# A change to a kernel

A Trainium2 kernel in Tile. Each change is traced through the code before it is run; then its result is given, and at the end why.

## The inputs

From the reference program:

~~~python
D_MODEL = 1024
BATCH = 1
SEQ = 512
DEPTH = 2
HEAD_DIM = 64
MIX_WIDTH = D_MODEL
N_HEADS_DIL = (MIX_WIDTH // 2) // HEAD_DIM
DIL_CONFIGS = ((128, 1), (512, 4), (2048, 16))
N_HEADS_MLA = (MIX_WIDTH // 2) // HEAD_DIM
MLA_NOPE = HEAD_DIM
MLA_ROPE = HEAD_DIM // 2
MLA_V = HEAD_DIM
Q_LORA = D_MODEL // 4
KV_LORA = D_MODEL // 8
D_FF = 4 * D_MODEL
ROPE_THETA = 10000.0
EPS = 1e-6
Q_BLOCK = 128
NEG_INF = -1e30
IN_SPLITS = (N_HEADS_DIL * HEAD_DIM, N_HEADS_DIL * HEAD_DIM, N_HEADS_DIL * HEAD_DIM, Q_LORA, KV_LORA, MLA_ROPE)
W_IN_COLS = sum(IN_SPLITS)
kernel_name = 'hybrid_dilated_mla_adaln_encoder'
_drawn_inputs = setup_inputs
def setup_inputs(seed: int = 0) -> dict:
    key = jax.random.key(seed)
    k = jax.random.split(key, 21)
    Ld = DEPTH
    f32 = jnp.float32
    def nrm(i, shape, fan_in, mult=1.0):
        return jax.random.normal(k[i], shape, f32) * (mult * fan_in ** -0.5)
    def gain(i, shape):
        return 1.0 + 0.02 * jax.random.normal(k[i], shape, f32)
    x = jax.random.normal(k[0], (BATCH, SEQ, D_MODEL), f32)
    c = jax.random.normal(k[1], (BATCH, D_MODEL), f32)
    offs = jax.random.randint(k[2], (BATCH, 1), 0, 1024, dtype=jnp.int32)
    positions = jnp.arange(SEQ, dtype=jnp.int32)[None, :] + offs
    return {
        'x': x,
        'c': c,
        'positions': positions,
        'w_mod': nrm(3, (Ld, D_MODEL, 6 * D_MODEL), D_MODEL, 0.5),
        'b_mod': 0.01 * jax.random.normal(k[4], (Ld, 6 * D_MODEL), f32),
        'g_norm_mix': gain(5, (Ld, D_MODEL)),
        'w_in': nrm(6, (Ld, D_MODEL, W_IN_COLS), D_MODEL),
        'g_q_dil': gain(7, (Ld, HEAD_DIM)),
        'g_k_dil': gain(8, (Ld, HEAD_DIM)),
        'g_cq': gain(9, (Ld, Q_LORA)),
        'w_q_up': nrm(10, (Ld, Q_LORA, N_HEADS_MLA * (MLA_NOPE + MLA_ROPE)), Q_LORA),
        'g_ckv': gain(11, (Ld, KV_LORA)),
        'w_kv_up': nrm(12, (Ld, KV_LORA, N_HEADS_MLA * (MLA_NOPE + MLA_V)), KV_LORA),
        'g_q_nope': gain(13, (Ld, MLA_NOPE)),
        'g_q_rope': gain(14, (Ld, MLA_ROPE)),
        'g_k_nope': gain(15, (Ld, MLA_NOPE)),
        'g_k_rope': gain(16, (Ld, MLA_ROPE)),
        'w_out': nrm(17, (Ld, MIX_WIDTH, D_MODEL), MIX_WIDTH),
        'g_norm_mlp': gain(18, (Ld, D_MODEL)),
        'w_mlp_in': nrm(19, (Ld, D_MODEL, D_FF), D_MODEL),
        'w_mlp_out': nrm(20, (Ld, D_FF, D_MODEL), D_FF),
    }
def setup_inputs(seed=0):
    import zlib
    import numpy as np
    out = dict(_drawn_inputs(seed))
    spreads = {}
    factors = {'g_norm_mix': 8.0,
     'g_q_dil': 8.0,
     'g_k_dil': 8.0,
     'g_cq': 8.0,
     'g_ckv': 8.0,
     'g_q_nope': 8.0,
     'g_q_rope': 8.0,
     'g_k_nope': 8.0,
     'g_k_rope': 8.0,
     'g_norm_mlp': 4.457}
    for name, (base, spread) in spreads.items():
        noise = np.random.default_rng([zlib.crc32(name.encode()), seed]).standard_normal(out[name].shape)
        drawn = base * np.exp(spread * noise) if base else spread * noise
        out[name] = jnp.asarray(drawn.astype(out[name].dtype))
    for name, factor in factors.items():
        out[name] = (out[name] * factor).astype(out[name].dtype)
    return out
~~~

## The kernel

This version passes the check below. Parts that the changes do not touch are left out, as marked.

~~~python
import math
from contextlib import ExitStack
import numpy as np
import concourse.bass as bass
import concourse.tile as tile
from concourse import mybir
from concourse._compat import with_exitstack
F32 = mybir.dt.float32
F32R = mybir.dt.float32r
I32 = mybir.dt.int32
AF = mybir.ActivationFunctionType
OP = mybir.AluOpType
AX = mybir.AxisListType
L = 2
D = 1024
S = 512
H = 8
EPS = 1e-6
NQ, NR = 64, 32
W_C = 416
CFGS = ((128, 1), (512, 4), (2048, 16))
SLOPES = [2.0 ** (-8.0 * (h + 1) / H) for h in range(H)]
C_BMOD, C_GMIX, C_GMLP, C_GQD, C_GKD, C_GCQ, C_GCKV, C_GQN, C_GKN, N_COL = 0, 48, 56, 64, 65, 66, 68, 69, 70, 71
@with_exitstack
def trunk(ctx: ExitStack, tc: tile.TileContext, a):
    nc = tc.nc
    V, A, G, T, SY = nc.vector, nc.scalar, nc.gpsimd, nc.tensor, nc.sync
    const = ctx.enter_context(tc.tile_pool(name="const", bufs=1))
    pool = ctx.enter_context(tc.tile_pool(name="pool", bufs=1))
    psum = ctx.enter_context(tc.tile_pool(name="psum", bufs=1, space=bass.MemoryType.PSUM))
    dram = ctx.enter_context(tc.tile_pool(name="dram", bufs=1, space=bass.MemoryType.DRAM))
    uid = [0]
# ... lines 33 to 43 stand in the diff
        return pool.tile([128, n], F32, tag="st", bufs=BUFS["st"], name=nm(name))
    def ps(tag, shape=(128, 512)):
        return psum.tile(list(shape), F32, tag=tag, bufs=BUFS[tag], name=nm(tag))
    def f(ap):
        return ap.bitcast(F32)
    def rot(i):
        return const.tile([128, 4, 2, 16], F32, tag=f"rot{i}", name=nm("rot"))
    def col(n, name):
        return const.tile([128, n], F32, name=nm(name))
    posc = const.tile([128, 4], I32, name="posc")
    SY.dma_start(posc, a["pos"].rearrange("(t p) -> p t", p=128))
    cs = col(8, "cs")
    SY.dma_start(cs, a["c"].rearrange("(p k) -> p k", k=8))
    inv = col(16, "inv")
    SY.dma_start(inv, bass.AP(tensor=a["inv"].tensor, offset=a["inv"].offset, ap=[[0, 128], [1, 16]]))
    pf = col(4, "pf")
    V.tensor_copy(pf, posc)
    ang = const.tile([128, 4, 16], F32, name="ang")
    for t in range(4):
        V.tensor_scalar(ang[:, t], inv, pf[:, t:t + 1], None, op0=OP.mult)
    kf = const.tile([128, 4, 16], F32, name="kf")
    V.tensor_scalar(kf, ang, 1.0 / (2 * math.pi), 12582912.0, op0=OP.mult, op1=OP.add)
    V.tensor_scalar(kf, kf, 12582912.0, None, op0=OP.subtract)
# ... lines 67 to 69 left out
    for cc in (c1, c2, c3):
        V.scalar_tensor_tensor(ang, kf, -cc, ang, op0=OP.mult, op1=OP.add)
# ... lines 72 to 74 left out
    V.tensor_scalar(kf, kf, -1.0, math.pi / 2, op0=OP.mult, op1=OP.add)
    sin = const.tile([128, 4, 16], F32, name="sin")
    cos = const.tile([128, 4, 16], F32, name="cos")
    A.activation(sin, ang, AF.Sin)
    A.activation(cos, kf, AF.Sin)
    pre = A.preload_act_table_set("natural_log_exp_and_others")
    tc.keep_in_program_order(pre)
    ctx.enter_context(tc.issue_after(pre.ins))
    e = small(8)
    A.activation(e, cs, AF.Exp, scale=-1.0)
    V.tensor_scalar(e, e, 1.0, None, op0=OP.add)
    V.reciprocal(e, e)
    V.tensor_tensor(cs, cs, e, op=OP.mult)
    csd = dram.tile([128, 8], F32, name="csd")
    SY.dma_start(csd, cs)
    cb = const.tile([128, D], F32, name="cb")
    csr = csd.rearrange("p k -> (p k)")
    SY.dma_start(cb, bass.AP(tensor=csr.tensor, offset=csr.offset, ap=[[0, 128], [1, D]]))
    modc = [col(48, f"mod{l}") for l in range(L)]
    cols = [col(N_COL, f"cols{l}") for l in range(L)]
# ... lines 95 to 101 stand in the diff
        V.tensor_tensor(modc[l][:, i0:i1], modc[l][:, i0:i1], cols[l][:, C_BMOD + i0:C_BMOD + i1], op=OP.add)
    amix = [col(8, f"am{l}") for l in range(L)]
    amlp = [col(8, f"al{l}") for l in range(L)]
    def mod_norm(l, second, early=False):
        b0 = 24 * second
        for i in range(16):
            mod_block(l, b0 + i, early)
        mod_done(l, b0, b0 + 16)
        dst = (amlp if second else amix)[l]
        g0 = C_GMLP if second else C_GMIX
        V.scalar_tensor_tensor(dst, modc[l][:, b0 + 8:b0 + 16], 1.0, cols[l][:, g0:g0 + 8],
                               op0=OP.add, op1=OP.mult)
    def mod_gate(l, second):
        b0 = 24 * second + 16
        for i in range(8):
            mod_block(l, b0 + i)
        mod_done(l, b0, b0 + 8)
    xT = [const.tile([128, S], F32, name=f"x{j}") for j in range(8)]
    for j in range(8):
        SY.dma_start(xT[j], a["xT"][j])
    ident = const.tile([128, 128], F32, name="ident")
    ones = const.tile([128, 128], F32, name="ones")
    SY.dma_start(ident, a["ident"])
    V.memset(ones, 1.0)
    mod_norm(0, 0, True)
    def rsqrt_tiny(v, n):
        y, t = small(n), small(n)
        A.activation(t, v, AF.Ln)
        A.activation(y, t, AF.Exp, scale=-0.5)
        V.tensor_tensor(t, v, y, op=OP.mult)
        V.scalar_tensor_tensor(t, t, -0.5, y, op0=OP.mult, op1=OP.mult)
        V.scalar_tensor_tensor(y, t, 1.5, y, op0=OP.add, op1=OP.mult)
        return y
    def load_split(src, n, shape=None, hi_eng=None, lo_eng=None):
        raw = pool.tile([128, 1024], F32, tag="raw", bufs=BUFS["raw"], name=nm("raw"))[:, :n]
        hi = pool.tile([128, 1024], F32R, tag="wh", bufs=BUFS["wh"], name=nm("wh"))[:, :n]
        lo = pool.tile([128, 1024], F32R, tag="wl", bufs=BUFS["wl"], name=nm("wl"))[:, :n]
        SY.dma_start(raw, src)
        A.activation(hi, raw, AF.Copy)
        (lo_eng or G).tensor_tensor(lo, raw, f(hi), op=OP.subtract)
        return hi, lo
    def mm3(out, sh, sl, mh, ml, first, last):
        T.matmul(out, sh, mh, start=first, stop=False)
        T.matmul(out, sl, mh, start=False, stop=False)
# ... lines 146 to 152 stand in the diff
            else:
                sq = s2([128, 256])
                A.activation(sq, xT[j][:, hf], AF.Square)
# ... lines 156 to 162 stand in the diff
        V.tensor_tensor(t, v, y, op=OP.mult)
# ... lines 164 to 170 stand in the diff
            V.scalar_tensor_tensor(lo, u, b_[:, j:j + 1], f(hi), op0=OP.add, op1=OP.subtract)
# ... lines 172 to 197 stand in the diff
            V.scalar_tensor_tensor(d, d, -1.0, d, op0=OP.mult, op1=OP.max)
            for h in range(8):
# ... lines 200 to 244 stand in the diff
    for l in range(L):
# ... lines 246 to 341 stand in the diff
            C = rot(2 * is_k)
            Sn = rot(2 * is_k + 1)
            ga = g[:, 0:16].rearrange("p (o d) -> p o d", o=1).to_broadcast([128, 4, 16])
            gb = g[:, 16:32].rearrange("p (o d) -> p o d", o=1).to_broadcast([128, 4, 16])
            V.tensor_tensor(C[:, :, 0], cos, ga, op=OP.mult)
            V.tensor_tensor(C[:, :, 1], cos, gb, op=OP.mult)
            V.tensor_tensor(Sn[:, :, 0], sin, gb, op=OP.mult)
# ... lines 349 to 476 stand in the diff
        for hf in HALF:
            for j in range(8):
                wh, wl = wo[j // 2]
                p = ps("mm")[:, :256]
                for k in range(4):
                    mm3(p, wh[:, j % 2, k], wl[:, j % 2, k], OT[4 + k][:, 0, hf], OT[4 + k][:, 1, hf], k == 0, k == 3)
                add_x(j, hf, p, gt1)
            norm(hf, amlp[l], modc[l][:, 24:32], h2h, h2l)
        mod_gate(l, 1)
        gt2 = modc[l][:, 40:48]
        if l + 1 < L:
            mod_norm(l + 1, 0)
# ... lines 489 to 495 stand in the diff
            V.tensor_tensor(r2[:, 1, hf], q, f(r2[:, 0, hf]), op=OP.subtract)
        def w1_tile(i):
            return tuple(t.rearrange("p (k m) -> p k m", k=8) for t in load_split(a["w1"][l, i], 1024))
        R2 = {}
        def mlp1(i, hf, w):
            n = hf.stop - hf.start
            p = ps("mm")[:, :n]
            for k in range(8):
                mm3(p, w[0][:, k], w[1][:, k], hx(h2h, k, hf.start, hf.stop), hx(h2l, k, hf.start, hf.stop), k == 0, k == 7)
            mlp1_post(p, hf, R2[i])
        FULL = slice(0, S)
# ... lines 507 to 513 stand in the diff
                    for i in range(4):
                        mlp1(i, hf, ws[i])
                rest = range(4, 8)
            else:
                rest = rng
            for i in rest:
                mlp1(i, FULL, w1_tile(i))
            if grp[1] - grp[0] == 8:
                for j in range(8):
                    w = tuple(t.rearrange("p (k m) -> p k m", k=8) for t in load_split(a["w2a"][l, grp[0] // 8, j], 1024))
                    p = ps("mm")
                    for k in range(8):
                        r2 = R2[grp[0] + k]
                        mm3(p, w[0][:, k], w[1][:, k], r2[:, 0], r2[:, 1], k == 0, k == 7)
                    add_x(j, FULL, p, gt2)
            else:
                gi = (grp[0] - 24) // 4
                ws = []
                for hf in ((FULL,) if gi == 0 else HALF):
                    n = hf.stop - hf.start
                    for j in range(8):
                        if j % 2 == 0 and len(ws) < 4:
                            ws.append(tuple(t.rearrange("p (j k m) -> p j k m", j=2, k=4)
                                            for t in load_split(a["w2b"][l, gi, j // 2], 1024)))
                        w = ws[j // 2]
                        p = ps("mm")[:, :n]
                        for k in range(4):
                            r2 = R2[grp[0] + k]
                            mm3(p, w[0][:, j % 2, k], w[1][:, j % 2, k], r2[:, 0, hf], r2[:, 1, hf], k == 0, k == 3)
                        add_x(j, hf, p, gt2)
                        if gi == 1 and l == L - 1:
                            SY.dma_start(a["out"][j][:, hf], xT[j][:, hf])
                    if gi == 1 and l + 1 < L:
                        norm(hf, amix[l + 1], modc[l + 1][:, 0:8], hh, hl)
def _layout(i):
    g = {k: np.ascontiguousarray(np.asarray(v)) for k, v in i.items()}
    ct = np.ascontiguousarray
    f32 = np.float32
    r = {}
    r["xT"] = ct(g["x"][0].T).reshape(8, 128, S)
    r["c"] = g["c"][0]
    r["pos"] = g["positions"][0]
    r["wmod"] = ct(g["w_mod"].transpose(0, 2, 1)).reshape(L, 48, 128, D)
    def cols(v):
        return v.reshape(L, -1, 128).transpose(0, 2, 1)
    def pad(v):
        return np.concatenate([v, np.zeros((L, 128 - v.shape[1]), f32)], 1)[:, :, None]
    def twice(v):
        return np.concatenate([v, v], 1)[:, :, None]
    r["cols"] = ct(np.concatenate([
# ... lines 564 to 573 stand in the diff
    w2 = g["w_mlp_out"]
    r["w2a"] = ct(w2[:, :3072].reshape(L, 3, 8, 128, 8, 128).transpose(0, 1, 4, 3, 2, 5)).reshape(L, 3, 8, 128, 1024)
    r["w2b"] = ct(w2[:, 3072:].reshape(L, 2, 4, 128, 4, 2, 128).transpose(0, 1, 4, 3, 5, 2, 6)).reshape(L, 2, 4, 128, 1024)
    r["ident"] = np.eye(128, dtype=f32)
    rel = np.abs(np.arange(S)[:, None] - np.arange(S)[None, :])
    n = sum(((rel % d == 0) & (rel // d <= wd // (2 * d))).astype(int) for wd, d in CFGS)
    r["lnc"] = np.where(n > 0, -np.log(np.maximum(n, 1)), 1e30).astype(f32).reshape(4, 128, S)
    r["inv"] = (np.float32(10000.0) ** (-np.arange(16, dtype=f32) / np.float32(16))).astype(f32)
    return r
def kernel(**inputs):
# ... lines 584 to 587 left out
    for name, v in _layout(inputs).items():
        arrays[f"in_{name}_dram"] = v
        aps[name] = nc.dram_tensor(f"in_{name}_dram", v.shape, mybir.dt.from_np(v.dtype), kind="ExternalInput").ap()
    aps["out"] = nc.dram_tensor("out_0_dram", (8, 128, S), F32, kind="ExternalOutput").ap()
# ... lines 592 to 594 left out
    return np.ascontiguousarray(r.results[0]["out_0_dram"].reshape(D, S).T)[None]
~~~

## The check

Each version is built for the chip and then run in the instruction-level simulator with its race detector on. The run must end, and the outputs must be finite and agree with the reference within bounds. A version can fail by a data race, a semaphore race, a deadlock, NaN or inf, wrong values, a read of memory that it has not written, or a refusal by the build. The simulator fills memory that was never written with NaN and refuses most reads of bytes that still belong to an earlier tile. Tile gives a tile its slot at its first write; tiles of one tag take their slots in the order in which the code first writes them, while other ready work may be reordered; a deadlock over slots is found when the kernel is built.

## Change 1, to the kernel above

~~~diff
--- before.py
+++ after.py
@@ -33,11 +33,9 @@
     def nm(p):
         uid[0] += 1
         return f"{p}{uid[0]}"
-    BUFS = dict(h=8, raw=2, wm=1, wh=4, wl=4, z=20, s=3, P=3, b=2, o=1, n=4, u=2, mm=4, sc=2, tr=2, st=12)
-    def z(shape, dt=F32, name="z"):
-        return pool.tile(shape, dt, tag="z", bufs=BUFS["z"], name=nm(name))
-    def ht(shape, dt=F32R, name="h"):
-        return pool.tile(shape, dt, tag="h", bufs=BUFS["h"], name=nm(name))
+    BUFS = dict(h=8, qk=8, ot=8, pt=4, zz=3, raw=2, wh=4, wl=4, P=3, b=2, s=2, o=1, st=12, mm=4, sc=2, tr=2)
+    def t4(tag, shape, dt=F32R):
+        return pool.tile(list(shape), dt, tag=tag, bufs=BUFS[tag], name=nm(tag))
     def s2(shape=(128, 512), dt=F32, tag="s"):
         return pool.tile(list(shape), dt, tag=tag, bufs=BUFS[tag], name=nm(tag))
     def small(n, name="t"):
@@ -95,7 +93,7 @@
     for l in range(L):
         SY.dma_start(cols[l], a["cols"][l])
     def mod_block(l, i, early=False):
-        w = z([128, D], F32, "wm") if early else s2([128, D], tag="wm")
+        w = t4(("qk", "ot")[i % 2] if early else "zz", [128, D], F32)
         SY.dma_start(w, a["wmod"][l, i])
         V.scalar_tensor_tensor(w, w, 1.0, cb, op0=OP.mult, op1=OP.mult, accum_out=modc[l][:, i:i + 1])
     def mod_done(l, i0, i1):
@@ -146,7 +144,8 @@
         T.matmul(out, sh, ml, start=False, stop=last)
     HALF = [slice(0, 256), slice(256, 512)]
     def norm(hf, A_, b_, hh, hl):
-        acc = s2([128, 256], tag="n")
+        w1_, w2_ = s2([128, 2, 256], tag="P"), s2([128, 2, 256], tag="P")
+        acc, v, y, t = w1_[:, 0], w1_[:, 1], w2_[:, 0], w2_[:, 1]
         for j in range(8):
             if j == 0:
                 A.activation(acc, xT[j][:, hf], AF.Square)
@@ -156,7 +155,6 @@
                 V.tensor_tensor(acc, acc, sq, op=OP.add)
         p = ps("mm")[:, :256]
         T.matmul(p, ones, acc, start=True, stop=True)
-        v, y, t = (s2([128, 256], tag="n") for _ in range(3))
         V.tensor_scalar(v, p, 1.0 / D, EPS, op0=OP.mult, op1=OP.add)
         A.activation(t, v, AF.Ln)
         A.activation(y, t, AF.Exp, scale=-0.5)
@@ -164,7 +162,7 @@
         V.scalar_tensor_tensor(t, t, -0.5, y, op0=OP.mult, op1=OP.mult)
         V.scalar_tensor_tensor(y, t, 1.5, y, op0=OP.add, op1=OP.mult)
         for j in range(8):
-            u = s2([128, 256], tag="u")
+            u = s2([128, 256], tag="b")
             V.scalar_tensor_tensor(u, xT[j][:, hf], A_[:, j:j + 1], y, op0=OP.mult, op1=OP.mult)
             hi, lo = hh[j // 2][:, j % 2, hf], hl[j // 2][:, j % 2, hf]
             A.activation(hi, u, AF.Identity, bias=b_[:, j:j + 1])
@@ -172,26 +170,26 @@
     def new_h():
         hh, hl = [], []
         for i in range(4):
-            hh.append(ht([128, 2, S]))
-            hl.append(ht([128, 2, S]))
+            hh.append(t4("h", [128, 2, S]))
+            hl.append(t4("h", [128, 2, S]))
         return hh, hl
     bias_d = dram.tile([4, 8, 128, S], F32, name="bias")
     def make_bias():
-        posr = z([128, S], I32)
+        posr = t4("ot", [128, S], I32)
         SY.dma_start(posr, bass.AP(tensor=a["pos"].tensor, offset=a["pos"].offset, ap=[[0, 128], [1, S]]))
         hl16 = []
         for src, n in ((posr, S), (posc, 4)):
-            it = z([128, 2, n], I32)
-            ft = z([128, 2, n])
+            it = t4("ot", [128, 2, n], I32)
+            ft = t4("ot", [128, 2, n], F32)
             V.tensor_scalar(it[:, 0], src, 16, None, op0=OP.arith_shift_right)
             V.tensor_scalar(it[:, 1], src, 65535, None, op0=OP.bitwise_and)
             V.tensor_copy(ft, it)
             hl16.append((ft[:, 0], ft[:, 1]))
         (rh, rl), (ch, cl) = hl16
         for qb in range(4):
-            ln = z([128, S])
+            ln = t4("ot", [128, S], F32)
             SY.dma_start(ln, a["lnc"][qb])
-            d, d2 = z([128, S]), z([128, S])
+            d, d2 = t4("ot", [128, S], F32), t4("ot", [128, S], F32)
             V.tensor_scalar(d, rh, ch[:, qb:qb + 1], None, op0=OP.subtract)
             V.tensor_scalar(d2, rl, cl[:, qb:qb + 1], None, op0=OP.subtract)
             V.scalar_tensor_tensor(d, d, 65536.0, d2, op0=OP.mult, op1=OP.add)
@@ -200,45 +198,39 @@
                 b = s2()
                 V.scalar_tensor_tensor(b, d, SLOPES[h], ln, op0=OP.mult, op1=OP.add)
                 SY.dma_start(bias_d[qb, h], b)
-    def softmax_pt(h, qb, score_fn, bias, pt):
-        sc = ps("sc")
-        score_fn(sc, qb)
-        m, l_, r_ = small(1), small(1), small(1)
-        P = s2(tag="P")
-        if bias:
-            b = s2(tag="b")
-            SY.dma_start(b, bias_d[qb, h])
-            V.tensor_tensor_reduce(P, sc, b, op0=OP.add, op1=OP.min, scale=1.0, scalar=3e38, accum_out=m)
-            A.activation(P, P, AF.Exp, bias=m, scale=-1.0, accum_out=l_)
-        else:
-            V.tensor_reduce(m, sc, axis=AX.X, op=OP.max, negate=True)
-            A.activation(P, sc, AF.Exp, bias=m, scale=1.0, accum_out=l_)
-        V.reciprocal(r_, l_)
-        G.tensor_scalar(P, P, r_, 0.0, op0=OP.mult, op1=OP.add)
-        tr = ps("tr", (128, 4, 128))
-        for kc in range(4):
-            T.transpose(tr[:, kc], P[:, kc * 128:(kc + 1) * 128], ident)
-        for i in range(2):
-            hi, lo = pt[i][0][:, :, qb * 128:(qb + 1) * 128], pt[i][1][:, :, qb * 128:(qb + 1) * 128]
-            src = tr[:, 2 * i:2 * i + 2]
-            A.activation(hi, src, AF.Copy)
-            V.tensor_tensor(lo, src, f(hi), op=OP.subtract)
-    def head(h, score_fn, bias, vfn, o):
-        pt = [(ht([128, 2, S]), ht([128, 2, S])) for _ in range(2)]
+    def head(h, hd, score, bias, vals, o):
+        pt = [(t4("pt", [128, 4, 256]), t4("pt", [128, 4, 256])) for _ in range(2)]
         for qb in range(4):
-            softmax_pt(h, qb, score_fn, bias, pt)
+            sc = ps("sc")
+            score(hd, sc, qb)
+            m, l_, r_ = small(1), small(1), small(1)
+            P = s2(tag="P")
+            if bias:
+                b = s2(tag="b")
+                SY.dma_start(b, bias_d[qb, h])
+                V.tensor_tensor_reduce(P, sc, b, op0=OP.add, op1=OP.min, scale=1.0, scalar=3e38, accum_out=m)
+                A.activation(P, P, AF.Exp, bias=m, scale=-1.0, accum_out=l_)
+            else:
+                V.tensor_reduce(m, sc, axis=AX.X, op=OP.max, negate=True)
+                A.activation(P, sc, AF.Exp, bias=m, scale=1.0, accum_out=l_)
+            V.reciprocal(r_, l_)
+            G.tensor_scalar(P, P, r_, 0.0, op0=OP.mult, op1=OP.add)
+            tr = ps("tr", (128, 4, 128))
+            for kc in range(4):
+                T.transpose(tr[:, kc], P[:, kc * 128:(kc + 1) * 128], ident)
+            c0 = (qb % 2) * 128
+            hi, lo = (t[:, :, c0:c0 + 128] for t in pt[qb // 2])
+            A.activation(hi, tr, AF.Copy)
+            V.tensor_tensor(lo, tr, f(hi), op=OP.subtract)
         po = ps("mm")
-        for kc in range(4):
-            for w in range(2):
-                T.matmul(po, vfn(kc), pt[kc // 2][w][:, kc % 2], start=(kc == 0 and w == 0), stop=(kc == 3 and w == 1))
+        for qh in range(2):
+            for kc in range(4):
+                for w in range(2):
+                    T.matmul(po[:, HALF[qh]], vals(hd, kc), pt[qh][w][:, kc], start=(kc == 0 and w == 0), stop=(kc == 3 and w == 1))
         lo = s2()
-        r = slice(64 * (h % 2), 64 * (h % 2) + 64)
+        r = slice(64 * hd, 64 * hd + 64)
         A.activation(lo[0:64], po[64:128], AF.Copy)
         V.tensor_tensor(o[r], po[0:64], lo[0:64], op=OP.add)
-    def o_split(o, ot):
-        A.activation(ot[:, 0], o, AF.Copy)
-        G.tensor_tensor(ot[:, 1], o, f(ot[:, 0]), op=OP.subtract)
-    late = []
     hh, hl = new_h()
     for hf in HALF:
         norm(hf, amix[0], modc[0][:, 0:8], hh, hl)
@@ -246,96 +238,66 @@
         cl = cols[l]
         def hx(t, k, c0, c1):
             return t[k // 2][:, k % 2, c0:c1]
-        kcol = col(1, "kcol")
+        OT = []
+        sm = (NQ + NR) ** -0.5
+        kcol, mcol = col(1, "kcol"), col(1, "mcol")
         V.tensor_tensor(kcol, cl[:, C_GQD:C_GQD + 1], cl[:, C_GKD:C_GKD + 1], op=OP.mult)
         V.tensor_scalar(kcol, kcol, -(64.0 ** -0.5), None, op0=OP.mult)
-        def group(src, n, halves):
-            ws = {}
-            def w(k):
-                i = k // 2
-                if i not in ws:
-                    hi, lo = load_split(src[i], 2 * n)
-                    ws[i] = (hi.rearrange("p (k n) -> p k n", k=2), lo.rearrange("p (k n) -> p k n", k=2))
-                return ws[i][0][:, k % 2], ws[i][1][:, k % 2]
-            banks = {}
-            for tbs in (((0, 1), (2, 3)) if halves else ((0, 1, 2, 3),)):
-                for tb in tbs:
-                    banks[tb] = ps("mm")[:, :n]
+        V.memset(mcol, sm)
+        V.tensor_tensor(mcol[:64], cl[:64, C_GQN:C_GQN + 1], cl[:64, C_GKN:C_GKN + 1], op=OP.mult)
+        V.tensor_scalar(mcol[:64], mcol[:64], sm, None, op0=OP.mult)
+        def group(src, n):
+            ws = []
+            for i in range(4):
+                hi, lo = load_split(src[i], 2 * n)
+                ws.append((hi.rearrange("p (k n) -> p k n", k=2), lo.rearrange("p (k n) -> p k n", k=2)))
+            for half in range(2):
+                banks = [ps("mm")[:, :n] for _ in range(2)]
                 for k in range(8):
-                    wh, wl = w(k)
-                    for tb in tbs:
-                        mm3(banks[tb], hx(hh, k, tb * 128, tb * 128 + 128), hx(hl, k, tb * 128, tb * 128 + 128),
-                            wh, wl, k == 0, k == 7)
-                for tb in tbs:
-                    yield tb, banks[tb]
-        QS = [z([128, 2, S], F32R, "qs") for _ in range(4)]
-        KH = [z([128, 2, S], F32R, "kh") for _ in range(4)]
-        KL = [z([128, 2, S], F32R, "kl") for _ in range(4)]
-        def qk_post(gi, dup, half):
-            for pr in range(4):
-                tr = ps("tr", (128, 2, 2, 128))
-                for hd in range(2):
                     for t in range(2):
-                        src = dup[t][:, 2 * pr + hd].rearrange("p a b -> p (a b)")
-                        T.transpose(tr[:, hd, t], src, ident)
-                src = tr.rearrange("p h t c -> p h (t c)")
-                if gi == 0:
-                    q = QS[pr][:, :, HALF[half]]
-                    A.activation(q, src, AF.Copy)
-                    V.tensor_tensor(q[64:128], src[64:128], f(q[64:128]), op=OP.subtract)
-                else:
-                    kh, kl = KH[pr][:, :, HALF[half]], KL[pr][:, :, HALF[half]]
-                    A.activation(kh, src, AF.Copy, scale=kcol)
-                    V.scalar_tensor_tensor(kl, src, kcol, f(kh), op0=OP.mult, op1=OP.subtract)
-        for gi in range(2):
-            dup = []
-            for tb, bank in group(a["win"][l, gi], 512, gi == 0):
-                sq = s2()
-                A.activation(sq, bank, AF.Square)
+                        c0 = half * 256 + t * 128
+                        mm3(banks[t], hx(hh, k, c0, c0 + 128), hx(hl, k, c0, c0 + 128),
+                            ws[k // 2][0][:, k % 2], ws[k // 2][1][:, k % 2], k == 0, k == 7)
+                yield half, banks
+        def dil_prep(pr):
+            QS, KH, KL = (t4("qk", [128, 2, S]) for _ in range(3))
+            VD = t4("qk", [128, 4, 2, 2, 64])
+            for half, banks in group(a["win"][l, pr], 384):
                 v = small(8)
-                V.tensor_reduce(v, sq.rearrange("p (h d) -> p h d", h=8), axis=AX.X, op=OP.add)
+                for t in range(2):
+                    sq = s2([128, 4, 64])
+                    A.activation(sq.rearrange("p h d -> p (h d)"), banks[t][:, 0:256], AF.Square)
+                    V.tensor_reduce(v[:, 4 * t:4 * t + 4], sq, axis=AX.X, op=OP.add)
                 V.tensor_scalar(v, v, 1.0 / 64, EPS, op0=OP.mult, op1=OP.add)
                 rs = rsqrt_tiny(v, 8)
-                dq = z([128, 8, 2, 64], F32, "dq")
-                V.tensor_tensor(dq, bank.rearrange("p (h o d) -> p h o d", h=8, o=1).to_broadcast([128, 8, 2, 64]),
-                                rs.rearrange("p (h o d) -> p h o d", o=1, d=1).to_broadcast([128, 8, 2, 64]), op=OP.mult)
-                dup.append(dq)
-                if len(dup) == 2:
-                    qk_post(gi, dup, tb // 2)
-                    dup = []
-        if l == 0:
-            make_bias()
-        VD = []
-        for tb, bank in group(a["win"][l, 2], 512, False):
-            vt = z([128, 8, 2, 64], F32R, "vd")
-            src = bank.rearrange("p (h d) -> p h d", h=8)
-            A.activation(vt[:, :, 0], src, AF.Copy)
-            V.tensor_tensor(vt[:, :, 1], src, f(vt[:, :, 0]), op=OP.subtract)
-            VD.append(vt)
-        kr = const.tile([128, 4, NR], F32, tag="kr", name=nm("kr"))
-        cn = [z([128, 2, 384], F32, "cn") for _ in range(2)]
-        for tb, bank in group(a["winc"][l], W_C, False):
-            sq = s2()
-            v = small(3)
-            for i, (c0, c1_) in enumerate(((0, 256), (256, 384), (384, 416))):
-                A.activation(sq[:, c0:c1_], bank[:, c0:c1_], AF.Square, scale=(c1_ - c0) ** -0.5, accum_out=v[:, i:i + 1])
-            V.tensor_scalar(v, v, EPS, None, op0=OP.add)
-            rs = rsqrt_tiny(v, 3)
-            c_ = cn[tb // 2][:, tb % 2]
-            V.tensor_scalar(c_[:, 0:256], bank[:, 0:256], rs[:, 0:1], None, op0=OP.mult)
-            V.tensor_scalar(c_[:, 256:384], bank[:, 256:384], rs[:, 1:2], None, op0=OP.mult)
-            V.tensor_scalar(kr[:, tb], bank[:, 384:416], rs[:, 2:3], None, op0=OP.mult)
-        CT = []
-        for i in range(3):
-            tr = ps("tr", (128, 4, 128))
-            for tb in range(4):
-                T.transpose(tr[:, tb], cn[tb // 2][:, tb % 2, i * 128:(i + 1) * 128], ident)
-            ct = z([128, 2, S], F32R, "ct")
-            src = tr.rearrange("p t c -> p (t c)")
-            g = cl[:, C_GCQ + i:C_GCQ + i + 1]
-            A.activation(ct[:, 0], src, AF.Copy, scale=g)
-            V.scalar_tensor_tensor(ct[:, 1], src, g, f(ct[:, 0]), op0=OP.mult, op1=OP.subtract)
-            CT.append(ct)
+                dq = t4("zz", [128, 2, 4, 2, 64], F32)
+                for t in range(2):
+                    V.tensor_tensor(dq[:, t], banks[t][:, 0:256].rearrange("p (h o d) -> p h o d", h=4, o=1).to_broadcast([128, 4, 2, 64]),
+                                    rs[:, 4 * t:4 * t + 4].rearrange("p (h o d) -> p h o d", o=1, d=1).to_broadcast([128, 4, 2, 64]),
+                                    op=OP.mult)
+                    src = banks[t][:, 256:384].rearrange("p (h d) -> p h d", h=2)
+                    vt = VD[:, 2 * half + t]
+                    A.activation(vt[:, :, 0], src, AF.Copy)
+                    V.tensor_tensor(vt[:, :, 1], src, f(vt[:, :, 0]), op=OP.subtract)
+                for is_k in range(2):
+                    tr = ps("tr", (128, 2, 2, 128))
+                    for hd in range(2):
+                        for t in range(2):
+                            T.transpose(tr[:, hd, t], dq[:, t, 2 * is_k + hd].rearrange("p a b -> p (a b)"), ident)
+                    src = tr.rearrange("p h t c -> p h (t c)")
+                    if is_k:
+                        kh, kl = KH[:, :, HALF[half]], KL[:, :, HALF[half]]
+                        A.activation(kh, src, AF.Copy, scale=kcol)
+                        V.scalar_tensor_tensor(kl, src, kcol, f(kh), op0=OP.mult, op1=OP.subtract)
+                    else:
+                        q = QS[:, :, HALF[half]]
+                        A.activation(q, src, AF.Copy)
+                        V.tensor_tensor(q[64:128], src[64:128], f(q[64:128]), op=OP.subtract)
+            def score(hd, sc, qb):
+                q = QS[:, hd, qb * 128:(qb + 1) * 128]
+                T.matmul(sc, q, KH[:, hd], start=True, stop=False)
+                T.matmul(sc, q, KL[:, hd], start=False, stop=True)
+            return score, lambda hd, kc: VD[:, kc, hd].rearrange("p a b -> p (a b)")
         def rope_tables(src, is_k):
             g = col(NR, "gr")
             SY.dma_start(g, bass.AP(tensor=src.tensor, offset=src.offset, ap=[[0, 128], [1, NR]]))
@@ -349,128 +311,150 @@
             V.tensor_scalar(Sn[:, :, 0], Sn[:, :, 0], -1.0, None, op0=OP.mult)
             V.tensor_tensor(Sn[:, :, 1], sin, ga, op=OP.mult)
             return C, Sn
-        Cq, Sq = rope_tables(a["gqr"][l], 0)
-        Ck, Sk = rope_tables(a["gkr"][l], 1)
-        sm = (NQ + NR) ** -0.5
-        mcol = col(1, "mcol")
-        V.memset(mcol, sm)
-        V.tensor_tensor(mcol[:64], cl[:64, C_GQN:C_GQN + 1], cl[:64, C_GKN:C_GKN + 1], op=OP.mult)
-        V.tensor_scalar(mcol[:64], mcol[:64], sm, None, op0=OP.mult)
-        krot = rot(4)
-        kv_ = kr.rearrange("p t (a d) -> p t a d", a=2)
-        t1 = s2([128, 4, 2, 16])
-        G.tensor_tensor(krot, kv_, Ck, op=OP.mult)
-        G.tensor_tensor(t1[:, :, 0], kv_[:, :, 1], Sk[:, :, 0], op=OP.mult)
-        G.tensor_tensor(t1[:, :, 1], kv_[:, :, 0], Sk[:, :, 1], op=OP.mult)
-        G.tensor_tensor(krot, krot, t1, op=OP.add)
-        OT = []
-        def pair_loop(score_of, bias, v_of, heads):
-            o = None
-            for h in heads:
-                if h % 2 == 0:
-                    o = s2(tag="o")
-                head(h, score_of(h), bias, v_of(h), o)
-                if h % 2:
-                    ot = z([128, 2, S], F32R, "ot")
-                    o_split(o, ot)
-                    OT.append(ot)
-        def dil_score(h):
-            def fn(sc, qb):
-                q = QS[h // 2][:, h % 2, qb * 128:(qb + 1) * 128]
-                T.matmul(sc, q, KH[h // 2][:, h % 2], start=True, stop=False)
-                T.matmul(sc, q, KL[h // 2][:, h % 2], start=False, stop=True)
-            return fn
-        pair_loop(dil_score, True, lambda h: lambda kc: VD[kc][:, h].rearrange("p a b -> p (a b)"), range(8))
-        wkv = load_split(a["wkv"][l], 1024)
-        for g in range(2):
-            wq = load_split(a["wq"][l, g], 768)
-            wqh, wql = (t.rearrange("p (k n) -> p k n", k=2) for t in wq)
-            QH, QL, MH, ML = ([z([128, 2, S], F32R, "mq") for _ in range(2)] for _ in range(4))
-            VM = [z([128, 2, 4, 2, 64], F32R, "vm") for _ in range(2)]
+        def latent():
+            kr = const.tile([128, 4, NR], F32, tag="kr", name=nm("kr"))
+            cn = [t4("ot", [128, 2, 384], F32) for _ in range(2)]
+            for half, banks in group(a["winc"][l], W_C):
+                sq = s2()
+                v = small(6)
+                for t in range(2):
+                    for i, (c0, c1_) in enumerate(((0, 256), (256, 384), (384, 416))):
+                        A.activation(sq[:, c0:c1_], banks[t][:, c0:c1_], AF.Square, scale=(c1_ - c0) ** -0.5,
+                                     accum_out=v[:, 3 * t + i:3 * t + i + 1])
+                V.tensor_scalar(v, v, EPS, None, op0=OP.add)
+                rs = rsqrt_tiny(v, 6)
+                for t in range(2):
+                    r_ = rs[:, 3 * t:3 * t + 3]
+                    V.tensor_scalar(cn[half][:, t, 0:256], banks[t][:, 0:256], r_[:, 0:1], None, op0=OP.mult)
+                    V.tensor_scalar(cn[half][:, t, 256:384], banks[t][:, 256:384], r_[:, 1:2], None, op0=OP.mult)
+                    V.tensor_scalar(kr[:, 2 * half + t], banks[t][:, 384:416], r_[:, 2:3], None, op0=OP.mult)
+            CT = []
+            for i in range(3):
+                tr = ps("tr", (128, 4, 128))
+                for tb in range(4):
+                    T.transpose(tr[:, tb], cn[tb // 2][:, tb % 2, i * 128:(i + 1) * 128], ident)
+                ct = t4("ot", [128, 2, S])
+                src = tr.rearrange("p t c -> p (t c)")
+                g = cl[:, C_GCQ + i:C_GCQ + i + 1]
+                A.activation(ct[:, 0], src, AF.Copy, scale=g)
+                V.scalar_tensor_tensor(ct[:, 1], src, g, f(ct[:, 0]), op0=OP.mult, op1=OP.subtract)
+                CT.append(ct)
+            Cq, Sq = rope_tables(a["gqr"][l], 0)
+            Ck, Sk = rope_tables(a["gkr"][l], 1)
+            krot = rot(4)
+            kv_ = kr.rearrange("p t (a d) -> p t a d", a=2)
+            t1 = s2([128, 4, 2, 16])
+            G.tensor_tensor(krot, kv_, Ck, op=OP.mult)
+            G.tensor_tensor(t1[:, :, 0], kv_[:, :, 1], Sk[:, :, 0], op=OP.mult)
+            G.tensor_tensor(t1[:, :, 1], kv_[:, :, 0], Sk[:, :, 1], op=OP.mult)
+            G.tensor_tensor(krot, krot, t1, op=OP.add)
+            return CT, Cq, Sq, krot
+        def mla_prep(pr, lat):
+            CT, Cq, Sq, krot = lat
+            wh, wl = load_split(a["wup"][l, pr], 640)
+            QH, QL, MH, ML = (t4("qk" if pr == 2 else "h", [128, 2, S]) for _ in range(4))
+            VM = t4("qk", [128, 4, 2, 2, 64])
             for half in range(2):
-                q96, k96 = z([128, 2, 4, 96]), z([128, 2, 4, 96])
+                v = small(12)
+                banks = []
                 for t in range(2):
                     tb = 2 * half + t
                     tk = slice(tb * 128, tb * 128 + 128)
-                    pq = ps("mm")[:, :384]
+                    bk = ps("mm")[:, :448]
+                    banks.append(bk)
+                    mm3(bk[:, 0:256], CT[2][:, 0, tk], CT[2][:, 1, tk], wh[:, 384:640], wl[:, 384:640], True, True)
                     for k in range(2):
-                        mm3(pq, CT[k][:, 0, tk], CT[k][:, 1, tk], wqh[:, k], wql[:, k], k == 0, k == 1)
-                    pk = ps("mm")
-                    mm3(pk, CT[2][:, 0, tk], CT[2][:, 1, tk], wkv[0][:, g * 512:(g + 1) * 512],
-                        wkv[1][:, g * 512:(g + 1) * 512], True, True)
-                    qv = pq.rearrange("p (h d) -> p h d", h=4)
-                    kv = pk.rearrange("p (h d) -> p h d", h=4)
-                    vh, vl = VM[half][:, t, :, 0], VM[half][:, t, :, 1]
-                    A.activation(vh, kv[:, :, 64:128], AF.Copy)
-                    V.tensor_tensor(vl, kv[:, :, 64:128], f(vh), op=OP.subtract)
-                    sq = s2()
-                    A.activation(sq[:, :384], pq, AF.Square)
-                    v = small(12)
-                    s_ = sq[:, :384].rearrange("p (h d) -> p h d", h=4)
-                    V.tensor_reduce(v[:, 0:4], s_[:, :, 0:64], axis=AX.X, op=OP.add)
-                    V.tensor_reduce(v[:, 8:12], s_[:, :, 64:96], axis=AX.X, op=OP.add)
-                    sk = s2()
-                    sk_ = sk[:, :256].rearrange("p (h d) -> p h d", h=4)
-                    A.activation(sk_, kv[:, :, 0:64], AF.Square)
-                    V.tensor_reduce(v[:, 4:8], sk_, axis=AX.X, op=OP.add)
-                    V.tensor_scalar(v[:, 0:8], v[:, 0:8], 1.0 / NQ, EPS, op0=OP.mult, op1=OP.add)
-                    V.tensor_scalar(v[:, 8:12], v[:, 8:12], 1.0 / NR, EPS, op0=OP.mult, op1=OP.add)
-                    rs = rsqrt_tiny(v, 12)
-                    def rb(c0, n):
-                        return rs[:, c0:c0 + 4].rearrange("p (h o) -> p h o", o=1).to_broadcast([128, 4, n])
-                    q9, k9 = q96[:, t], k96[:, t]
-                    V.tensor_tensor(q9[:, :, 0:64], qv[:, :, 0:64], rb(0, 64), op=OP.mult)
-                    V.tensor_tensor(k9[:, :, 0:64], kv[:, :, 0:64], rb(4, 64), op=OP.mult)
-                    xr = s2([128, 2, 4, 32])
-                    V.tensor_tensor(xr[:, 0], qv[:, :, 64:96], rb(8, 32), op=OP.mult)
+                        mm3(bk[:, 256:448], CT[k][:, 0, tk], CT[k][:, 1, tk], wh[:, k * 192:(k + 1) * 192],
+                            wl[:, k * 192:(k + 1) * 192], k == 0, k == 1)
+                    sq = s2([128, 320])
+                    A.activation(sq, bk[:, 128:448], AF.Square)
+                    V.tensor_reduce(v[:, 4 * t:4 * t + 4], sq[:, 0:256].rearrange("p (h d) -> p h d", h=4), axis=AX.X, op=OP.add)
+                    V.tensor_reduce(v[:, 8 + 2 * t:10 + 2 * t], sq[:, 256:320].rearrange("p (h d) -> p h d", h=2), axis=AX.X, op=OP.add)
+                V.tensor_scalar(v[:, 0:8], v[:, 0:8], 1.0 / NQ, EPS, op0=OP.mult, op1=OP.add)
+                V.tensor_scalar(v[:, 8:12], v[:, 8:12], 1.0 / NR, EPS, op0=OP.mult, op1=OP.add)
+                rs = rsqrt_tiny(v, 12)
+                n96 = t4("zz", [128, 2, 4, 96], F32)
+                for t in range(2):
+                    tb = 2 * half + t
+                    bk = banks[t]
+                    src = bk[:, 0:128].rearrange("p (h d) -> p h d", h=2)
+                    vt = VM[:, tb]
+                    A.activation(vt[:, :, 0], src, AF.Copy)
+                    V.tensor_tensor(vt[:, :, 1], src, f(vt[:, :, 0]), op=OP.subtract)
+                    n9 = n96[:, t]
+                    V.tensor_tensor(n9[:, :, 0:64], bk[:, 128:384].rearrange("p (h d) -> p h d", h=4),
+                                    rs[:, 4 * t:4 * t + 4].rearrange("p (h o) -> p h o", o=1).to_broadcast([128, 4, 64]), op=OP.mult)
+                    xr = s2([128, 2, 2, 32])
+                    V.tensor_tensor(xr[:, 0], bk[:, 384:448].rearrange("p (h d) -> p h d", h=2),
+                                    rs[:, 8 + 2 * t:10 + 2 * t].rearrange("p (h o) -> p h o", o=1).to_broadcast([128, 2, 32]), op=OP.mult)
                     x0 = xr[:, 0].rearrange("p h (a d) -> p h a d", a=2)
                     x1 = xr[:, 1].rearrange("p h (a d) -> p h a d", a=2)
                     def tb4(t_):
-                        return t_.rearrange("p (o d) -> p o d", o=1).to_broadcast([128, 4, 16])
+                        return t_.rearrange("p (o d) -> p o d", o=1).to_broadcast([128, 2, 16])
                     for i in range(2):
                         G.tensor_tensor(x1[:, :, i], x0[:, :, 1 - i], tb4(Sq[:, tb, i]), op=OP.mult)
                     for i in range(2):
                         G.tensor_tensor(x0[:, :, i], x0[:, :, i], tb4(Cq[:, tb, i]), op=OP.mult)
-                    G.tensor_tensor(q9[:, :, 64:96], xr[:, 0], xr[:, 1], op=OP.add)
-                    G.tensor_copy(k9[:, :, 64:96], krot[:, tb].rearrange("p (o a) d -> p o (a d)", o=1).to_broadcast([128, 4, 32]))
-                for pr in range(2):
-                    for src9, is_k in ((q96, False), (k96, True)):
-                        tr = ps("tr", (128, 2, 2, 128))
-                        for hd in range(2):
-                            for t in range(2):
-                                T.transpose(tr[:96, hd, t], src9[:, t, 2 * pr + hd], ident)
-                        src = tr.rearrange("p h t c -> p h (t c)")[:96]
-                        dh, dl = ((MH, ML) if is_k else (QH, QL))
-                        dh, dl = dh[pr][:96, :, HALF[half]], dl[pr][:96, :, HALF[half]]
-                        if is_k:
-                            A.activation(dh, src, AF.Copy, scale=mcol[:96])
-                            V.scalar_tensor_tensor(dl, src, mcol[:96], f(dh), op0=OP.mult, op1=OP.subtract)
-                        else:
-                            A.activation(dh, src, AF.Copy)
-                            V.tensor_tensor(dl, src, f(dh), op=OP.subtract)
-            def mla_score(h):
-                def fn(sc, qb):
-                    i, j = (h % 4) // 2, h % 2
-                    qs = slice(qb * 128, (qb + 1) * 128)
-                    mm3(sc, QH[i][:96, j, qs], QL[i][:96, j, qs], MH[i][:96, j], ML[i][:96, j], True, True)
-                return fn
-            pair_loop(mla_score, False,
-                      lambda h: lambda kc: VM[kc // 2][:, kc % 2, h % 4].rearrange("p a b -> p (a b)"),
-                      range(4 * g, 4 * g + 4))
-        mod_gate(l, 0)
+                    G.tensor_tensor(n9[:, 2:4, 64:96], xr[:, 0], xr[:, 1], op=OP.add)
+                    G.tensor_copy(n9[:, 0:2, 64:96], krot[:, tb].rearrange("p (o a) d -> p o (a d)", o=1).to_broadcast([128, 2, 32]))
+                for is_k in range(2):
+                    tr = ps("tr", (128, 2, 2, 128))
+                    for hd in range(2):
+                        for t in range(2):
+                            T.transpose(tr[:96, hd, t], n96[:, t, (0 if is_k else 2) + hd], ident)
+                    src = tr.rearrange("p h t c -> p h (t c)")[:96]
+                    dh, dl = (MH, ML) if is_k else (QH, QL)
+                    dh, dl = dh[:96, :, HALF[half]], dl[:96, :, HALF[half]]
+                    if is_k:
+                        A.activation(dh, src, AF.Copy, scale=mcol[:96])
+                        V.scalar_tensor_tensor(dl, src, mcol[:96], f(dh), op0=OP.mult, op1=OP.subtract)
+                    else:
+                        A.activation(dh, src, AF.Copy)
+                        V.tensor_tensor(dl, src, f(dh), op=OP.subtract)
+            def score(hd, sc, qb):
+                qs = slice(qb * 128, (qb + 1) * 128)
+                mm3(sc, QH[:96, hd, qs], QL[:96, hd, qs], MH[:96, hd], ML[:96, hd], True, True)
+            return score, lambda hd, kc: VM[:, kc, hd].rearrange("p a b -> p (a b)")
+        def heads(pr, bias, prepared):
+            score, vals = prepared
+            o = s2(tag="o")
+            for hd in range(2):
+                head(2 * pr + hd, hd, score, bias, vals, o)
+            ot = t4("ot", [128, 2, S])
+            A.activation(ot[:, 0], o, AF.Copy)
+            G.tensor_tensor(ot[:, 1], o, f(ot[:, 0]), op=OP.subtract)
+            OT.append(ot)
         gt1 = modc[l][:, 16:24]
         def add_x(j, hf, p, gt):
             V.scalar_tensor_tensor(xT[j][:, hf], p, gt[:, j:j + 1], xT[j][:, hf], op0=OP.mult, op1=OP.add)
         def out_tile(half, jj):
             hi, lo = load_split(a["wout"][l, half, jj], 1024)
             return (hi.rearrange("p (j k m) -> p j k m", j=2, k=4), lo.rearrange("p (j k m) -> p j k m", j=2, k=4))
-        for jj in range(4):
-            wh, wl = out_tile(0, jj)
-            for j2 in range(2):
-                p = ps("mm")
-                for k in range(4):
-                    mm3(p, wh[:, j2, k], wl[:, j2, k], OT[k][:, 0], OT[k][:, 1], k == 0, k == 3)
-                add_x(2 * jj + j2, slice(0, S), p, gt1)
+        def out_dil(i):
+            for jj in (2 * i, 2 * i + 1):
+                wh, wl = out_tile(0, jj)
+                for j2 in range(2):
+                    p = ps("mm")
+                    for k in range(4):
+                        mm3(p, wh[:, j2, k], wl[:, j2, k], OT[k][:, 0], OT[k][:, 1], k == 0, k == 3)
+                    add_x(2 * jj + j2, slice(0, S), p, gt1)
+        p = dil_prep(0)
+        if l == 0:
+            make_bias()
+        heads(0, True, p)
+        heads(1, True, dil_prep(1))
+        lat = latent()
+        heads(2, True, dil_prep(2))
+        mod_gate(l, 0)
+        p = dil_prep(3)
+        m0 = mla_prep(0, lat)
+        heads(3, True, p)
+        out_dil(0)
+        heads(0, False, m0)
+        out_dil(1)
+        heads(1, False, mla_prep(1, lat))
+        heads(2, False, mla_prep(2, lat))
+        heads(3, False, mla_prep(3, lat))
         mod_norm(l, 1)
         h2h, h2l = new_h()
         wo = [out_tile(1, jj) for jj in range(4)]
@@ -489,7 +473,7 @@
             hh, hl = new_h()
         def mlp1_post(p, hf, r2):
             n = hf.stop - hf.start
-            r, q = s2([128, n]), s2([128, n])
+            r, q = s2([128, n], tag="P"), s2([128, n])
             A.activation(r, p, AF.Relu)
             V.tensor_tensor(q, r, r, op=OP.mult)
             A.activation(r2[:, 0, hf], r, AF.Square)
@@ -507,7 +491,7 @@
         for grp in ((0, 8), (8, 16), (16, 24), (24, 28), (28, 32)):
             rng = range(*grp)
             for i in rng:
-                R2[i] = z([128, 2, S], F32R, "r2")
+                R2[i] = t4(("qk", "ot")[i % 2], [128, 2, S])
             if grp[0] == 0:
                 ws = [w1_tile(i) for i in range(4)]
                 for hf in HALF:
@@ -564,10 +548,13 @@
         cols(g["b_mod"]), cols(g["g_norm_mix"]), cols(g["g_norm_mlp"]), twice(g["g_q_dil"]), twice(g["g_k_dil"]),
         cols(g["g_cq"]), cols(g["g_ckv"]), pad(g["g_q_nope"]), pad(g["g_k_nope"])], 2))
     w = g["w_in"].reshape(L, 4, 2, 128, -1)
-    r["win"] = ct(w[..., :1536].reshape(L, 4, 2, 128, 3, 512).transpose(0, 4, 1, 3, 2, 5)).reshape(L, 3, 4, 128, 1024)
+    r["win"] = ct(w[..., :1536].reshape(L, 4, 2, 128, 3, 4, 128).transpose(0, 5, 1, 3, 2, 4, 6)).reshape(L, 4, 4, 128, 768)
     r["winc"] = ct(w[..., 1536:].transpose(0, 1, 3, 2, 4)).reshape(L, 4, 128, 2 * W_C)
-    r["wq"] = ct(g["w_q_up"].reshape(L, 2, 128, 2, 384).transpose(0, 3, 2, 1, 4)).reshape(L, 2, 128, 768)
-    r["wkv"] = g["w_kv_up"]
+    q = g["w_q_up"].reshape(L, 2, 128, 4, 2, 96)
+    q = np.concatenate([q[..., :64].reshape(L, 2, 128, 4, 128), q[..., 64:].reshape(L, 2, 128, 4, 64)], -1)
+    kv = g["w_kv_up"].reshape(L, 128, 4, 2, 128)
+    kv = np.concatenate([kv[..., 64:].reshape(L, 128, 4, 128), kv[..., :64].reshape(L, 128, 4, 128)], -1)
+    r["wup"] = ct(np.concatenate([q.transpose(0, 3, 2, 1, 4).reshape(L, 4, 128, 384), kv.transpose(0, 2, 1, 3)], -1))
     r["gqr"], r["gkr"] = g["g_q_rope"], g["g_k_rope"]
     r["wout"] = ct(g["w_out"].reshape(L, 2, 4, 128, 4, 2, 128).transpose(0, 1, 4, 3, 5, 2, 6)).reshape(L, 2, 4, 128, 1024)
     r["w1"] = ct(g["w_mlp_in"].reshape(L, 8, 128, 32, 128).transpose(0, 3, 2, 1, 4)).reshape(L, 32, 128, 1024)
~~~

### Trace

1. Hunks in diff order.
- BUFS and helpers: `z`, `ht` and tags z, n, u, wm go. Tags qk=8, ot=8, pt=4, zz=3 arrive, s drops 3→2, and `t4` is added.
- `mod_block`: w in qk/ot when early, else zz.
- `norm`: acc, v, y, t become halves of two P tiles; u moves to b.
- `new_h`, `make_bias`: h and ot tiles.
- `head`: softmax inlined, pt split by query half, two PV groups in one `po` bank.
- Layer body: per-pair `dil_prep`, `latent`, `mla_prep`, `heads`, `out_dil`, with a new order.
- MLP: r in P, R2 in qk/ot.
- `_layout`: win [L,4,4,128,768], wup [L,4,128,640].

2. Space, in KiB per partition.
- Before: h 32, raw 8, wm 4, wh 16, wl 16, z 80, s 6, P 6, b 4, o 2, n 4, u 2 = 180, or 184,320 bytes, plus st.
- After: h 32, qk 32, ot 32, pt 16, zz 12, raw 8, wh 16, wl 16, P 6, b 4, s 4, o 2 = 180, the same 184,320 bytes.
- The widest st tile stays `small(12)`. kcol, mcol, kr, gr and rot in const keep their sizes. PSUM stays at 4+2+2 = 8 banks. No growth.

3. Does `make_bias` overflow ot=8? First writes: posr, it, ft, it, ft, then ln, d, d2 at qb 0, eight in all. At qb 1, ft twice is still live through rh, rl, ch, cl, but posr and both `it` are dead after `V.tensor_copy(ft, it)`. A fixed rotation would put the eleventh tile on a live ft. The passing kernel rules that rotation out: it kept 12 QS/KH/KL tiles live in z=20 while `make_bias` (17) went by, so slots come from a free pool. Live peak is 2 ft + 3 + the next 3 = 8.

4. ot over the layer. heads(0) and heads(1) leave OT 2. `latent` adds cn 2 and CT 3, giving 7, and cn dies after the transposes. heads(2) and heads(3) bring OT 4 + CT 3 = 7. `heads(0, False, m0)` makes 8. `out_dil(1)` is then the last reader of OT[0..3], freeing four. By heads(3, False), CT has seen its last read in `mla_prep(3, lat)`. OT[4..7] end at the second `out_tile` use, before R2 is written. The tag fits exactly, with no tile waiting on a later one.

5. qk. Each `dil_prep` takes 4, first written VD, QS, KH, KL. dil 2 is finished by heads(2) before dil 3. dil 3 plus VM of m0 is 5. m1 takes one. m2 takes 4+1 while only older VMs can linger. m3 takes VM only. In the MLP each group of eight uses 4 qk + 4 ot, read by `w2a` before the group after next needs slots. It fits.

6. h=8. hh/hl fill all eight until the last `group`, which is in `dil_prep(3)`. Is `mla_prep(0, lat)`, the first to take h afterwards, traced earlier? No: `p = dil_prep(3)` precedes `m0 = mla_prep(0, lat)`. `dil_prep` drains its generator before returning, so all hh readers come first. m0 4 and m1 4 make 8; m3 needs m0's slots, which heads(0, False) ended. `h2h, h2l = new_h()` follows heads(3, False).

7. Small tags.
- wh/wl: `group` holds four; the next load follows both halves.
- P: two in norm, one in `head`, one r in MLP, against 3.
- s: `mlp1_post` has q alone; `head` has lo; `mla_prep` has sq then xr; `latent` has sq then t1. At most two overlap.
- zz: one dq, n96 or `mod_block` w at a time.
- pt: four per head; the next head waits for the PV matmuls, which depend on nothing later.
- mm: two banks per half, against four.
Executed in program order, every allocation finds a free slot, so the per-tag order cannot close a cycle.

8. `po`, two groups in one bank. qh=0 issues 8 matmuls on columns 0:256, then qh=1 starts on 256:512. The Trainium skill's PSUM page says a `first_mm` clears the bank's bits but not the data, and breaks only a group still open. qh=0 has already had `stop` at kc=3, w=1 and matmuls complete in order, so its sums stay. The same holds for `bk`: 0:256 closes with `True, True` before 256:448 opens.

9. Dilated indices. The win transpose (0,5,1,3,2,4,6) gives pair, k-chunk, 128, 2, (q,k,v), 128, so each k has 384 columns: q0 q1 k0 k1 v0 v1. `dq[:, t, 2 * is_k + hd]` picks q at 0,1 and k at 2,3. v[4t..4t+4] fills 8 columns for t=0,1. VD[:, 2*half+t] covers token blocks 0..3, and `VD[:, kc, hd]` is 128 columns, hi then lo. For qb=3, pt[1] columns 128:256 are written; all 256 columns of both pt pairs are written before PV.

10. MLA indices. wup holds q chunk 0 (192), chunk 1 (192), then kv 256 as v, v, k, k. bk: v 0:128, k 128:256, q 256:384, q rope 384:448. sq of 128:448 reduces to k0 k1 q0 q1 and two rope sums; v columns 0..7 and 8..11 are all written before `V.tensor_scalar`. n96 rows 0:2 get krot and 2:4 the rotated q; every one of 96 columns is written before the transpose, which picks k at 0 and q at 2.

11. Operands and names. G ops touch only xr, n9, krot, P, o and ot, all SBUF. Each V op has one PSUM input. F32R matmul operands are still written as F32R. mcol is written at the layer's top from cl, before any mla use; a layer-1 rewrite of rot comes after layer 0's readers. gt1 is produced by `mod_gate(l, 0)` before `out_dil(0)`. Removed `late` and `z` have no printed use left. Left-out lines 67 to 74 and the host setup are not judged.

12. Order of xT. `out_dil` changes xT before the MLA heads run, but hh was already formed in SBUF from the earlier xT, and Tile's tracking orders the norm's reads before the adds. The second output projection uses OT[4..7], and gt1 in both cases, so the sum is unchanged.

13. Weighing. No race, unwritten read or illegal operand appears. The riskiest new access is the write of OT[4] into the exactly full ot tag; OT 4 + CT 3 leaves the eighth slot, and `out_dil(1)` frees four before the next. The forecast is a pass; the residual risk is a slot deadlock.

Verdict before the run: it passes the check (chance of passing: 88 in 100).

### Result

The version passed the check.

## Why change 1 passed

A near version deadlocked:

~~~text
DeadlockException: Deadlock detected!
Tile rot1777_8119 (needed by I-8121, InstTensorTensor from kernel.py::308) is waiting for a slot of tag 'rot0' of pool 'const' (bufs=1); all of that tag's slots are held by rot370_1487.
Tile rot1778_8120 (needed by I-8123, InstTensorTensor from kernel.py::310) is waiting for a slot of tag 'rot1' of pool 'const' (bufs=1); all of that tag's slots are held by rot371_1488.
Tile ot776_3060 (needed by I-3061, InstActivation from kernel.py::424) is waiting for a slot of tag 'ot' of pool 'pool' (bufs=8); all of that tag's slots are held by ot229_875, ot335_1287, ot364_1466, ot366_1474, ot368_1482, ot482_1918, ot588_2330, ot682_2695.
[cut]
~~~

From that version to this one:

~~~diff
--- before.py
+++ after.py
@@ -425,4 +425,18 @@
             G.tensor_tensor(ot[:, 1], o, f(ot[:, 0]), op=OP.subtract)
             OT.append(ot)
+        gt1 = modc[l][:, 16:24]
+        def add_x(j, hf, p, gt):
+            V.scalar_tensor_tensor(xT[j][:, hf], p, gt[:, j:j + 1], xT[j][:, hf], op0=OP.mult, op1=OP.add)
+        def out_tile(half, jj):
+            hi, lo = load_split(a["wout"][l, half, jj], 1024)
+            return (hi.rearrange("p (j k m) -> p j k m", j=2, k=4), lo.rearrange("p (j k m) -> p j k m", j=2, k=4))
+        def out_dil(i):
+            for jj in (2 * i, 2 * i + 1):
+                wh, wl = out_tile(0, jj)
+                for j2 in range(2):
+                    p = ps("mm")
+                    for k in range(4):
+                        mm3(p, wh[:, j2, k], wl[:, j2, k], OT[k][:, 0], OT[k][:, 1], k == 0, k == 3)
+                    add_x(2 * jj + j2, slice(0, S), p, gt1)
         p = dil_prep(0)
         if l == 0:
@@ -432,21 +446,14 @@
         lat = latent()
         heads(2, True, dil_prep(2))
-        heads(3, True, dil_prep(3))
-        for pr in range(4):
-            heads(pr, False, mla_prep(pr, lat))
         mod_gate(l, 0)
-        gt1 = modc[l][:, 16:24]
-        def add_x(j, hf, p, gt):
-            V.scalar_tensor_tensor(xT[j][:, hf], p, gt[:, j:j + 1], xT[j][:, hf], op0=OP.mult, op1=OP.add)
-        def out_tile(half, jj):
-            hi, lo = load_split(a["wout"][l, half, jj], 1024)
-            return (hi.rearrange("p (j k m) -> p j k m", j=2, k=4), lo.rearrange("p (j k m) -> p j k m", j=2, k=4))
-        for jj in range(4):
-            wh, wl = out_tile(0, jj)
-            for j2 in range(2):
-                p = ps("mm")
-                for k in range(4):
-                    mm3(p, wh[:, j2, k], wl[:, j2, k], OT[k][:, 0], OT[k][:, 1], k == 0, k == 3)
-                add_x(2 * jj + j2, slice(0, S), p, gt1)
+        p = dil_prep(3)
+        m0 = mla_prep(0, lat)
+        heads(3, True, p)
+        out_dil(0)
+        heads(0, False, m0)
+        out_dil(1)
+        heads(1, False, mla_prep(1, lat))
+        heads(2, False, mla_prep(2, lat))
+        heads(3, False, mla_prep(3, lat))
         mod_norm(l, 1)
         h2h, h2l = new_h()
~~~

The tightest place is tag `ot`, with eight slots. When MLA head pair 0 writes its output, the tag holds OT[0] to OT[3], the three CT tiles and OT[4]: 4 + 3 + 1 = 8. The next MLA pair needs a ninth. CT is last read by `mla_prep(3, lat)`, which is later, so only the dilated outputs can leave. `out_dil(1)`, issued before `heads(1, False, mla_prep(1, lat))`, is their last reader and frees four slots.

The near version ran every MLA pair first and projected OT[0] to OT[3] afterwards. Its message lists eight holders of `ot`. By name order they are likely two dilated outputs (ot229, ot335), three CT (ot364, ot366, ot368), two more dilated outputs (ot482, ot588) and OT[4] (ot682). The waiter ot776 is then the second MLA output. CT waits for `mla_prep(3, lat)`, and the projection stands after all heads in the order of the shared tags, so nothing can free a slot. The `rot0` and `rot1` waits are likely the next layer queued behind it.

Moving `mod_gate(l, 0)` ahead supplies `gt1`, which the earlier projection needs. The rule is from the stated check (first writes of a tag keep code order) and the message.

On a chip. No chip run of this version is shown, and a pass in the simulator leaves that open.

The trace in hindsight. The forecast was right. Step 4 decided it: OT 4 + CT 3, then the eighth tile, then `out_dil(1)` as the last reader of OT[0..3]; the near version's eight holders fit that count. Step 11 is false in "G ops touch only xr, n9, krot, P, o and ot": `latent` also has G write t1 and read kr, Ck and Sk, and `load_split` has G read raw and hi and write lo; the writes of x1 and x0 (views of xr) also read Sq and Cq, and in `head` the G op on P reads r_. All are SBUF, so its legality finding holds. Step 11's "Each V op has one PSUM input" is false too: `V.tensor_copy(ft, it)` has none; at most one is right. Step 12's "`out_dil` changes xT before the MLA heads run" holds only for `out_dil(0)`: `out_dil(1)` is issued after `heads(0, False, m0)`. Its conclusion stands, since the MLA heads do not read xT. The pass settles the slot-deadlock doubt. Lines 67 to 74 and the host setup stayed unjudged.

To carry over. When tiles of different lifetimes share an exactly full tag, count the live tiles at each new first write and check that the last reader of some held tile is issued before the write that needs one slot too many.
